# A change to a kernel

A Trainium2 kernel in raw Bass. Each change is traced through the code before it is run; then its result is given, and at the end why.

## The inputs

From the reference program:

~~~python
D_MODEL = 1024
BATCH = 1
SEQ = 256
DEPTH = 1
HG_HEADS = 4
HG_DK = 128
HG_DV = 128
HG_KEY_WIDTH = HG_HEADS * HG_DK
HG_WIDTH = HG_HEADS * HG_DV
HG_CHUNK = 64
MB_HEADS = 8
MB_DH = 64
MB_WIDTH = MB_HEADS * MB_DH
MB_BLOCK = 256
MB_TOPK = 3
MB_QCHUNK = 16
REL_BUCKETS = 32
REL_MAX_DIST = 128
N_GROUPS = 4
EXPERTS_PER_GROUP = 8
N_EXPERTS = N_GROUPS * EXPERTS_PER_GROUP
TOP_K = 2
EXPERT_HIDDEN = 512
MOE_BLOCK = 128
DN_ALPHA = (2.0 * DEPTH) ** 0.25
DN_BETA = (8.0 * DEPTH) ** -0.25
NORM_EPS = 1e-5
IN_SIZES = (HG_KEY_WIDTH, HG_KEY_WIDTH, HG_WIDTH, HG_WIDTH, MB_WIDTH, MB_WIDTH, MB_WIDTH, D_MODEL, D_MODEL)
IN_COLS = sum(IN_SIZES)
DEPTH_2 = 2
FOX_HEADS = 8
FOX_HEAD_DIM = 64
DIFF_HEADS = 4
DIFF_HEAD_DIM = 64
DIFF_V_DIM = 2 * DIFF_HEAD_DIM
FOX_WIDTH = FOX_HEADS * FOX_HEAD_DIM
DIFF_WIDTH = DIFF_HEADS * DIFF_V_DIM
MIX_WIDTH = FOX_WIDTH + DIFF_WIDTH
D_FF = 2816
Q_BLOCK = 128
ROPE_THETA = 10000.0
FFN_RES_WEIGHT = 0.5
IN_COLS_2 = int(sum(IN_SPLITS))
def setup_inputs(seed=0):
    out = dict(first_inputs(seed))
    for name, value in second_inputs(seed + 1).items():
        if name != "x":
            out[name + "_2"] = value
    return out
def setup_inputs(seed=0):
    import zlib
    import numpy as np
    out = dict(_drawn_inputs(seed))
    spreads = {}
    factors = {'lb_logits': 3.875,
     'hg_norm_g': 2.798,
     'rel_bias': 3.114,
     'b_group': 4.058,
     'b_expert': 4.35,
     'ffn1_norm_2': 4.287,
     'lambda_q1_2': 4.528,
     'diff_subln_2': 17.005,
     'ffn2_norm_2': 5.815,
     'final_norm_2': 7.493,
     'mix_norm_2': 2.973,
     'lambda_q2_2': 3.714,
     'lambda_k2_2': 3.305}
    for name, (base, spread) in spreads.items():
        noise = np.random.default_rng([zlib.crc32(name.encode()), seed]).standard_normal(out[name].shape)
        drawn = base * np.exp(spread * noise) if base else spread * noise
        out[name] = __import__('jax').numpy.asarray(drawn.astype(out[name].dtype))
    for name, factor in factors.items():
        out[name] = (out[name] * factor).astype(out[name].dtype)
    return out
~~~

## The kernel

This version passes the check below. Parts that the changes do not touch are left out, as marked.

~~~python
import math
from contextlib import ExitStack
import numpy as np
import concourse.bass as bass
from concourse import mybir
F32 = mybir.dt.float32
F32R = mybir.dt.float32r
I32 = mybir.dt.int32
ALU = mybir.AluOpType
ACT = mybir.ActivationFunctionType
AX = mybir.AxisListType
P = 128
T = 256
TT = T // P
D = 1024
KB = D // P
# ... lines 17 to 19 left out
MB_HEADS = 8
DH = 64
BUCKETS = 32
# ... lines 23 to 25 left out
EXPERTS = GROUPS * PER_GROUP
ROUTED = GROUPS + EXPERTS
TOP_K = 2
# ... lines 29 to 34 left out
PER_SLOT = 24
SLOT = PER_SLOT * P
RING = 8
PLACES = (6, 7, 0, 1, 5)
HI_BUFS = 3
PART_A = 16
FIRST_RAW = 4
VCOLS = 256
V_SLOTS = 4
T_BLOCKS = 36
# ... lines 45 to 50 stand in the diff
WITH_FORGET = MIX_ORDER.index("v2")
FORGET_BANKS = (6, 7)
HEADS_AT = ("d0", "d1", "d2", "d3", "f0", "f1", "f2", "f3")
VALUES_AT = ("v2", "v3", "v0", "v1")
PARTNERS_AFTER = {1: (0, 1), 3: (2,), 4: (3,)}
# ... lines 56 to 62 left out
LAYER_AT = FIRST_SLOTS + MOE_SLOTS
WINDOWS = T // WIN
GROUP = P // WIN
ASSIGNED = T * TOP_K
# ... lines 67 to 69 left out
LOCAL = T
SEEN = (slice(0, P), slice(P, 3 * P))
CONSTS = {"ident": P, "ones": P, "tri": P, "tri_strict": P, "band": SUB * SUB,
          "blk": P // SUB, "one_row": 2 * WIN - 1, "rev_group": GROUPS, "rev_expert": EXPERTS, "bucket": T,
# ... lines 74 to 80 left out
    at, out = 0, {}
# ... lines 82 to 96 left out
    return u % 4 if u < 8 else u % 2
def slot_of_block(i):
    n = i // 3
    return n if n < V_FIRST else n + V_SLOTS
def quarter_at(n):
# ... lines 102 to 114 stand in the diff
FIRST_SPLIT = FIRST_SLOTS + 2 * (THIRDS - 1)
FIRST_H = KB + PAIRS + 2 + KB
class Chain:
    def __init__(self, eng, sem):
        self.eng, self.sem, self.n = eng, sem, 0
# ... lines 120 to 133 left out
def program(nc, x_in, first_w, moe_w, layer_w, consts_in, late_in, iota_in, params_in, rows_in, b_v_in, out):
    ctx = ExitStack()
    with ctx:
        def sb(name, shape, dt=F32):
            return ctx.enter_context(nc.sbuf_tensor(name, shape, dt))
        def overlaid(name, shape, before, parts, after):
            with nc.sbuf_tensor(name, shape, F32) as first:
                pass
            if before:
                sb(f"{name}_before", [P, before])
# ... lines 144 to 146 left out
            return first, *later
        sems = {}
        def S(name):
            if name not in sems:
                sems[name] = ctx.enter_context(nc.semaphore(name))
            return sems[name]
# ... lines 153 to 160 left out
        ring, lo_first, w_hi, lo_last = overlaid("ring", [P, RING, SLOT], 0, {
# ... lines 162 to 170 left out
        meta = sb("meta", [1, 2 * EXPERTS], I32)
# ... lines 172 to 184 left out
        area, hi_front, skip_front, lo_front, hi_back, lo_back, _, h_split, hid_own = overlaid(
# ... lines 186 to 214 left out
        AREA_SLOTS = EXPERT_SLOTS * SLOT
        iota, picked = area[:, AREA_SLOTS:AREA_SLOTS + WINDOWS * P], area[:, AREA_SLOTS + WINDOWS * P:AREA_SLOTS + 10 * P]\
# ... lines 217 to 220 left out
        two = {n: after_sums[:, 4 * T + i * P:4 * T + (i + 1) * P] for i, n in enumerate(("sg", "hid", "hid_t"))}
        pick = after_sums[:, 6 * T:6 * T + TT * WIN].rearrange("p (j n) -> p j n", j=TT)
# ... lines 223 to 233 left out
        forget_masks = (h_t[:, 0:6, :].rearrange("p n t -> p (n t)").rearrange("p (h k) -> p h k", k=3 * P),
                        area[:, AREA - 6 * T:AREA].rearrange("p (h k) -> p h k", k=3 * P))
        gate_pair = three["ffn"].rearrange("p (n s) t -> p n s t", n=2)
        pair_t = (probs_t[:, :, :, :].rearrange("p u j t -> p u (j t)"),
                  three["ffn"].rearrange("p (u j) t -> p u (j t)", u=2))
        scratch = nc.dram_tensor("bias_rows_dram", [8, 2 * T], F32, kind="Internal").ap()
        forget_rows = nc.dram_tensor("forget_rows_dram", [8, T], F32, kind="Internal").ap()
# ... lines 241 to 247 stand in the diff
        def wide_hi(k):
            return lo_last[:, 0, (8 + k) * T:(9 + k) * T] if k < 4 else h_hi[:, k - 4, :]
        def wide_lo(k):
            return lo_last[:, 0, k * T:(k + 1) * T]
# ... lines 252 to 255 left out
        def first_raw(n):
            return ring[:, PLACES[n % FIRST_RAW], :]
        def first_lo(n):
            place = PLACES[n % FIRST_RAW]
# ... lines 260 to 264 left out
        def first_slot_used(eng, n):
            if n < AB_AT:
                eng.wait_ge(S("slot_used"), n + 1)
            elif n < AB_AT + 2:
                eng.wait_ge(S("ab_done"), 3 * (n - AB_AT + 1))
            elif n % 2 == AB_AT % 2:
# ... lines 271 to 278 left out
        def first_width(n):
            return V_SLOTS * KB // 2 * P if V_FIRST <= n < V_FIRST + V_SLOTS else KB * P if n == FIRST_SLOTS - 1 else SLOT
# ... lines 281 to 354 left out
        def slot_width(q):
            n = q % LAYER_SLOTS
            if is_ffn(q):
                n = n if n < MIX_AT else n - FFN2_AT
                return SLOT if n < GU_SLOTS - 1 else PART_A * P if n == GU_SLOTS - 1 else CHUNKS * P
# ... lines 360 to 362 left out
        def lo_of(q):
            place = PLACES[q % len(PLACES)]
# ... lines 365 to 367 left out
        def a_part(q):
            n = q % LAYER_SLOTS
            odd = has_b(q) and (n if n < MIX_AT else n - FFN2_AT) % 2
            return slice(0, KB * P if odd else PART_A * P if has_b(q) else slot_width(q))
        def b_part(q):
            return slice(a_part(q).stop, SLOT)
        EXPERT_SLOT_USED = ("expert_slot0_used", "expert_slot1_used", "expert_slot2_used", "down_done")
# ... lines 375 to 386 stand in the diff
        seen = probs[:, :, :, :].rearrange("p u j t -> p u (j t)")[:, :, 0:3 * P]
        seen_t = probs_t[:, :, :, :].rearrange("p u j t -> p u (j t)")[:, :, 0:3 * P]
# ... lines 389 to 396 stand in the diff
            for n in range(FIRST_SLOTS):
                if n == 0:
                    for i, landed in enumerate(third_landed):
                        cols = slice(THIRD * i, THIRD * (i + 1))
                        sp.dma_start(first_raw(0)[:, cols], first_w[0][:, cols]).then_inc(landed, 16)
                    sp.dma_start(params[:], params_in).then_inc(S("params_loaded"), 16)
                    continue
                if n == 2:
                    sp.dma_start(rows[:], rows_in).then_inc(S("tables_loaded"), 16)
                    sp.dma_start(consts[:], consts_in).then_inc(S("tables_loaded"), 16)
                if n >= FIRST_RAW:
                    first_slot_used(sp, n - FIRST_RAW)
                sp.dma_start(first_raw(n), first_w[n]).then_inc(layer_full[n % FIRST_RAW], 16)
                if n == V_FIRST:
                    everywhere = bass.AP(tensor=b_v_in.tensor, offset=0, ap=[[0, P], [1, V_SLOTS * VCOLS]])
                    sp.dma_start(b_v, everywhere).then_inc(S("tables_loaded"), 16)
# ... lines 413 to 439 stand in the diff
            settled(sp)
            for q in range(LAYERS * LAYER_SLOTS):
                at = q % len(PLACES)
                if q == len(PLACES) - 1:
                    sp.wait_ge(S("moe_done"), 1)
                elif q >= len(PLACES):
                    slot_consumed(sp, q - len(PLACES))
                cols = slice(0, slot_width(q))
                sp.dma_start(ring[:, PLACES[at], cols], layer_w[q][:, cols]).then_inc(layer_full[at], 16)
                layer, n = divmod(q - len(PLACES), LAYER_SLOTS)
                for i in PARTNERS_AFTER.get(n - MIX_AT, ()):
                    pair = slice(2 * i, 2 * i + 2)
                    sp.wait_ge(S("qk_read"), PAIRED * layer + i + 1)
                    for b in range(P // 32):
                        to, of = slice(32 * b, 32 * b + 32), slice(32 * (b ^ 1), 32 * (b ^ 1) + 32)
                        sp.dma_start(partner[to, pair, :], qk[of, pair, :]).then_inc(partner_landed[i % 2], 16)
                if layer >= 0 and n - MIX_AT == SPREAD_AFTER:
                    sp.wait_ge(S("ncum_ready"), layer + 1)
                    sp.dma_start(forget_rows, ncum[0:8, :]).then_inc(S("ncum_stored"), 16)
                    sp.wait_ge(S("ncum_stored"), 16 * (layer + 1))
                    sp.wait_ge(S("rope_done"), 4 * (layer + 1))
                    for i in range(2):
                        src = bass.AP(tensor=forget_rows.tensor, offset=4 * i * T, ap=[[0, P], [T, 4], [1, T]])
                        sp.dma_start(forget_masks[i][:, :, P:3 * P], src).then_inc(S(f"forget_landed{i}"), 16)
            for p in range(PAIRS):
                pair = slice(2 * p, 2 * p + 2)
                sp.wait_ge(S("h_made"), p + 1)
                sp.dma_start(out[:, pair, :], h_t[:, pair, :]).then_inc(S("stored"), 16)
            sp.wait_ge(S("stored"), 16 * PAIRS)
        @block.gpsimd
        def _(pool):
# ... lines 471 to 477 left out
            pool.dma_start(copies, bass.AP(tensor=scratch.tensor, offset=0, ap=[[0, P], [1, rows_of]]))\
                .then_inc(S("bias_moved"), 16)
            pool.wait_ge(S("bias_moved"), 2 * 16)
            src = bass.AP(tensor=copies.tensor, offset=P - 1, ap=[[rows_of - 1, P], [2 * T, MB_HEADS], [1, LOCAL]])
            pool.dma_start(bias, src).then_inc(S("bias_moved"), 16)
# ... lines 483 to 490 left out
            def normalised(layer, n):
                pool.wait_ge(S("pair_recip_ready"), 8 * layer + n + 1)
                first = 2 * (n % 2)
# ... lines 494 to 509 left out
            def scaled(layer, f):
                for c in range(CHUNKS):
                    n = CHUNKS * (2 * layer + f) + c
                    pool.wait_ge(S("gate_scaled"), n + 1)
                    up = gate_pair[:, n % 2, 1, :]
                    pool.tensor_tensor(up, up, stat[:, 3, :], ALU.mult).then_inc(S("up_scaled"), 1)
# ... lines 516 to 528 left out
            for p in range(PAIRS):
                pair = slice(2 * p, 2 * p + 2)
# ... lines 531 to 548 left out
        def _(pe):
            def half(bank, i, parts=P):
# ... lines 551 to 557 left out
            def second_norm_sums():
                for p in range(PAIRS):
                    pe.wait_ge(S("x_updates"), PAIRS + p + 1)
                    for k in (2 * p, 2 * p + 1):
                        last = pe.matmul(half(0, 0), ones, x_t[:, k, :], start=k == 0, stop=k == KB - 1)
                last.then_inc(S("sum_ready"), 1)
# ... lines 564 to 569 left out
                for i in range(2):
                    pe.wait_ge(S("folded"), 3 + i)
                    for k in (4 + 2 * i, 5 + 2 * i):
                        for j in range(TT):
                            last = pe.matmul(ps[1][:, j:j + 1], h_t[:, k, j * P:(j + 1) * P], ones[:, 0:1],
                                             start=i == j == 0 and k == 4, stop=k == KB - 1, skip_group_check=True)
                last.then_inc(S("sum_ready"), 1)
# ... lines 577 to 591 left out
            def score(n):
# ... lines 593 to 596 left out
                for j in range(TT):
                    for unit in range(2):
                        rows_of = slice(DH * unit, DH * (unit + 1))
                        last = pe.matmul(ps[2 + unit][:, SEEN[j]], mq[rows_of, n, j * P:(j + 1) * P],
                                         mk[rows_of, n, 0:(j + 1) * P], start=True, stop=True)
                last.then_inc(S("score_done"), 1)
            def turn(n):
# ... lines 604 to 606 left out
                for unit in range(2):
                    for i in range(3):
                        last = pe.transpose(ps[6 + unit][:, i * P:(i + 1) * P],
                                            seen[:, 2 * (n % 2) + unit, i * P:(i + 1) * P], ident)
                last.then_inc(S("turned"), 1)
            def values(n):
# ... lines 613 to 618 left out
                for i in range(TT):
                    for unit in range(2):
                        at = 512 + (2 * n + unit) * DH
                        last = pe.matmul(ps[5][DH * unit:DH * (unit + 1), i * P:T], vtok[:, i, at:at + DH],
                                         seen_t[:, unit, i * T:(i + 1) * T - i * P], start=i == 0, stop=i == TT - 1,
                                         skip_group_check=True)
                last.then_inc(S("o_ready"), 1)
            pe.wait_ge(S("x_loaded"), 16)
            def diagonal(d):
                pe.wait_ge(S("band_p_ready"), d + 1)
                for h in range(HG_HEADS):
                    last = pe.matmul(ps[4][WIN * h:WIN * (h + 1), 0:T], const("one_row")[:, WIN - 1 - d:2 * WIN - 1 - d],
                                     band_p[:, d % 2, h, :], start=d == 0, stop=d == SUB - 1)
                last.then_inc(S("band_done"), 1)
            def turn_band():
                pe.wait_ge(S("band_rows_ready"), 1)
                for j in range(TT):
                    last = pe.transpose(ps[4][:, j * P:(j + 1) * P], band_rows[:, j * P:(j + 1) * P], ident)
                last.then_inc(S("band_turned"), 1)
            def level(m):
# ... lines 639 to 644 left out
                for h in range(HG_HEADS):
                    if m == 3:
                        last = pe.matmul(ps[7][:, h * P:(h + 1) * P], k_hg[:, h, 0:P], q_hg[:, h, P:T],
                                         start=True, stop=True)
                    for j in range(TT if m < 3 else 0):
                        late_t = q_hg[:, h, j * P:(j + 1) * P].rearrange("p (c two l) -> p c two l", two=2, l=n)[:, :, 1, :]
                        at = (2 * h + j) * (P // 2)
                        last = pe.matmul(ps[(2, 3, 6)[m]][:, at:at + P // 2].rearrange("p (c l) -> p c l", l=n),
                                         k_hg[:, h, j * P:(j + 1) * P], late_t, start=True, stop=True)
                last.then_inc(S("level_done"), 1)
            def hg_out():
# ... lines 656 to 658 left out
                for h in range(HG_HEADS):
# ... lines 660 to 662 left out
                    last = pe.matmul(ps[bank][:, h % 2 * T + P:(h % 2 + 1) * T], vtok[:, 1, h * P:(h + 1) * P],
                                     hg_scores[:, h, 2, :], start=False, stop=True, skip_group_check=True)
                last.then_inc(S("hg_o_ready"), 1)
            def hg_sums():
                pe.wait_ge(S("hg_sq_ready"), 1)
                for n in range(HG_HEADS * TT):
                    last = pe.matmul(ps[3][:, n:n + 1], sq[:, n // 2, n % 2 * P:(n % 2 + 1) * P], ones[:, 0:1],
                                     start=True, stop=True)
                last.then_inc(S("hg_sum_ready"), 1)
            def hg_factors():
                pe.wait_ge(S("factor_ready"), 1)
                for n in range(HG_HEADS * TT):
                    last = pe.matmul(ps[6 + n // 4][:, n % 4 * P:(n % 4 + 1) * P],
                                     diff_stat[:, n:n + 1].to_broadcast([P, P]), ident, start=True, stop=True)
                last.then_inc(S("factor_spread"), 1)
# ... lines 678 to 810 left out
            for j in range(2, KB):
# ... lines 812 to 815 left out
                for k in range(KB):
                    last = out_block(j, k)
                if j % 2:
                    last.then_inc(S("wide_done"), 1)
                elif j == 6:
                    last.then_inc(S("slot_used"), 1)
# ... lines 822 to 829 left out
            pe.matmul(half(0, 0), ones, x_t[:, KB - 1, :], start=False, stop=True).then_inc(S("sum_ready"), 1)
# ... lines 831 to 855 left out
            for j in range(TT):
                for k in range(KB):
                    last = pe.transpose(ps[4 + 2 * j + k // 4][:, k % 4 * P:(k % 4 + 1) * P],
                                        h_t[:, k, j * P:(j + 1) * P], ident)
            last.then_inc(S("x_tok_done"), 1)
# ... lines 861 to 878 left out
            def combine(start, told=None):
                for side in range(2):
                    for g in range(GROUP):
                        rows_of = slice(WIN * g, WIN * (g + 1))
                        m = pe.matmul(half(4 + g, side), y[rows_of, side, :], share_t[rows_of, :],
# ... lines 884 to 893 stand in the diff
            pe.wait_ge(S("combine_zero"), 1)
# ... lines 895 to 905 stand in the diff
                    settled(pe)
                    for j in range(TT):
                        for g in range(GROUP):
                            m = pe.matmul(ps[2][WIN * g:WIN * (g + 1), 0:T], pick[:, j, :],
                                          x_tok[:, j, T * g:T * (g + 1)], start=j == 0, stop=j == TT - 1)
                    m.then_inc(S("picked_done"), 1)
                    pe.wait_ge(S("picked_ready"), before + w + 1)
                    settled(pe)
                    for side in range(2):
                        m = pe.transpose(ps[1][:, P * (1 + side):P * (2 + side)], picked[:, side, :], ident)
                    m.then_inc(S("picked_turned"), 1)
# ... lines 917 to 923 stand in the diff
                                          start=k == 0, stop=k == KB - 1)
                        if k == 2:
                            m.then_inc(S("expert_slot0_used"), 1)
                        elif k == 5:
                            m.then_inc(S("expert_slot1_used"), 1)
                    m.then_inc(S("up_done"), 1)
                    pe.wait_ge(S("y_ready"), before + w + 1)
# ... lines 931 to 934 left out
                    m.then_inc(S("share_turned"), 1)
                    pe.wait_ge(S("hid_ready"), before + w + 1)
                    settled(pe)
                    pe.transpose(ps[1][:, 0:P], two["hid"], ident).then_inc(S("hid_turned"), 1)
# ... lines 939 to 945 stand in the diff
                                          start=k == 0, stop=k == 3)
                        if k == 0:
                            m.then_inc(S("expert_slot2_used"), 1)
                    m.then_inc(S("down_done"), 1)
            with pe.Fori(0, ROUNDS) as turn:
# ... lines 951 to 957 stand in the diff
            def norm_sum(value):
                pe.wait_ge(S("sq_summed"), value - 1)
                pe.matmul(half(norm_bank(value), 0), ones, sq[:, 0, :], start=True, stop=True).then_inc(S("sum_ready"), 1)
            def weight_product(out_ap, q, at, b_hi, b_lo, start, stop, **flags):
                return product(out_ap, hi_of(q)[:, at:at + P], lo_of(q)[:, at:at + P], b_hi, b_lo,
# ... lines 963 to 975 left out
            def swiglu(layer, f):
# ... lines 977 to 980 left out
                def gate_up(c):
# ... lines 982 to 984 left out
                    elif value > 1 and first_bank == norm_bank(value):
                        pe.wait_ge(S("var_ready"), 3 + value)
                    elif value == 1 and first_bank == 4:
# ... lines 988 to 1010 left out
                def down(j):
# ... lines 1012 to 1030 left out
            def mixer(layer):
# ... lines 1032 to 1038 left out
                def project(u):
# ... lines 1040 to 1046 left out
                    for part, k in sorted(order, key=lambda n: n[1]) if u == 0 else order:
# ... lines 1048 to 1051 left out
                        first = part == k == 0 if u == 0 else k == 0
# ... lines 1053 to 1095 left out
                def turn(n):
# ... lines 1097 to 1201 left out
        def _(act):
# ... lines 1203 to 1206 left out
            def squares(waited, value):
                for p in range(PAIRS):
                    act.wait_ge(S(waited), PAIRS * (value - 1) + p + 1)
                    settled(act)
                    pair = slice(2 * p, 2 * p + 2)
                    act.activation(sq[:, pair, :], x_t[:, pair, :], ACT.Square).then_inc(S("sq_ready"), 1)
# ... lines 1213 to 1227 left out
            def split_hi(n):
                act.wait_ge(layer_full[n % FIRST_RAW], 16 * (n // FIRST_RAW + 1))
                if n >= HI_BUFS:
                    first_slot_used(act, n - HI_BUFS)
                if n < 2:
                    for i in range(THIRDS):
                        if n == 0:
                            act.wait_ge(third_landed[i], 16)
# ... lines 1236 to 1250 left out
            def copy_levels():
                act.wait_ge(S("level_done"), 4)
                act.wait_ge(S("intra_ready"), 1)
                for m in range(3):
                    n = SUB << m
                    src = ps[(2, 3, 6)[m]][:, :].rearrange("p (h j c l) -> p h j c l", h=4, j=TT, l=n)
# ... lines 1257 to 1267 left out
            def evacuate(u):
# ... lines 1269 to 1274 left out
                for side in range(2):
                    b = BLOCK_ORDER[i + side]
                    src, by = ps[bank][:, side * T:(side + 1) * T], param("b_in", b)
# ... lines 1278 to 1298 left out
            def hg_hi(i):
                act.wait_ge(S("hg_normed"), i + 1)
                pair = slice(2 * i, 2 * i + 2)
                act.copy(hi_front[:, pair, :], h_t[:, pair, :]).then_inc(S("h_hi_ready"), 1)
# ... lines 1303 to 1392 left out
            with act.Fori(0, EXPERTS) as e:
                packed = act.value_load(meta[0:1, bass.ds(e, 1)], min_val=1,
                                        max_val=16 * (EXPERTS + ASSIGNED // WIN) + WINDOWS)
                before, passes = packed // 16, packed % 16
                with act.Fori(0, passes) as w:
                    act.wait_ge(S("picked_done"), before + w + 1)
                    settled(act)
                    act.copy(picked, ps[2][:, 0:T].rearrange("p (s n) -> p s n", s=2)).then_inc(S("picked_ready"), 1)
                    act.wait_ge(S("up_done"), before + w + 1)
                    settled(act)
                    act.activation(two["sg"], ps[0][:, 0:P], ACT.Silu).then_inc(S("moe_silu"), 1)
                    act.wait_ge(S("share_turned"), before + w + 1)
                    settled(act)
                    act.copy(share_t, ps[2][:, T:2 * T]).then_inc(S("share_t_ready"), 1)
                    act.wait_ge(S("down_done"), before + w + 1)
                    settled(act)
                    act.copy(y, ps[3][:, 0:T].rearrange("p (s n) -> p s n", s=2)).then_inc(S("y_ready"), 1)
            act.copy(lbs[:, 0:1], lbs[:, 4:5]).then_inc(S("moe_done"), 1)
# ... lines 1411 to 1417 stand in the diff
                act.copy(hi_of(q)[:, cols], ring[:, PLACES[q % len(PLACES)], cols]).then_inc(S("hi_a_ready"), 1)
            def hi_b(q):
                if has_b(q) and q < LAYERS * LAYER_SLOTS:
                    cols = b_part(q)
                    act.copy(hi_of(q)[:, cols], ring[:, PLACES[q % len(PLACES)], cols]).then_inc(S("hi_b_ready"), 1)
# ... lines 1423 to 1428 left out
            def square(p):
                pair = slice(2 * p, 2 * p + 2)
                act.activation(sq[:, pair, :], x_t[:, pair, :], ACT.Square).then_inc(S("sq_ready"), 1)
# ... lines 1432 to 1512 left out
            def mixer(layer):
                at = LAYER_SLOTS * layer + MIX_AT
                value = 3 * layer + 2
                def evacuate(u):
# ... lines 1517 to 1519 left out
                    for j in range(TT):
                        src = ps[FORGET_BANKS[j]][:, 0:VCOLS] if u == WITH_FORGET else \
# ... lines 1522 to 1544 left out
                def diff_root(i):
                    pair = h_t[:, 2 * i:2 * i + 2, :]
# ... lines 1547 to 1625 left out
        def _(dve):
# ... lines 1627 to 1631 left out
            def scores_in(n):
# ... lines 1633 to 1636 left out
                first = 2 * (n % 2)
# ... lines 1638 to 1647 left out
            def reciprocals(n):
                dve.wait_ge(S("exp_ready"), n + 1)
                first = 2 * (n % 2)
# ... lines 1651 to 1701 left out
            def rms_factor(value):
                dve.wait_ge(S("sum_ready"), 4 + value)
                ts(stat[:, 1, :], half_of(norm_bank(value)), 1.0 / D, EPS, ALU.mult, ALU.add).then_inc(S("var_ready"), 1)
# ... lines 1705 to 1739 left out
            def factor_of_tokens(bank, sums, n):
                dve.wait_ge(S("sum_ready"), sums)
                ts(r_tok[:], ps[bank][:, 0:TT], 1.0 / D, EPS, ALU.mult, ALU.add).then_inc(S("var_ready"), 1)
# ... lines 1743 to 1747 left out
            def second_norm():
# ... lines 1749 to 1751 left out
                for p in range(PAIRS):
                    pair = x_t[:, 2 * p:2 * p + 2, :]
                    stt(pair, over(ps[0][:, 0:T], 2), -1.0 / D, pair, ALU.mult, ALU.add).then_inc(S("centred"), 1)
# ... lines 1755 to 1760 left out
                ts(r_tok[:], ps[1][:, 0:TT], 1.0 / D, EPS, ALU.mult, ALU.add).then_inc(S("var_ready"), 1)
# ... lines 1762 to 1783 left out
            def residual_scaled(p):
                pair = x_t[:, 2 * p:2 * p + 2, :]
                tt(pair, pair, over(stat[:, 2, :], 2), ALU.mult).then_inc(S("scaled"), 1)
# ... lines 1787 to 1891 left out
            def hg_norm(i):
# ... lines 1893 to 1896 left out
                tt(h_t[:, pair, :], grow[:, pair, :], halves(6 + i), ALU.mult).then_inc(S("hg_normed"), 1)
# ... lines 1898 to 2001 left out
            for p in range(PAIRS):
                pair = x_t[:, 2 * p:2 * p + 2, :]
                stt(pair, over(ps[0][:, 0:T], 2), -1.0 / D, pair, ALU.mult, ALU.add).then_inc(S("centred"), 1)
# ... lines 2005 to 2014 left out
            ts(r_tok[:], ps[1][:, 0:TT], 1.0 / D, EPS, ALU.mult, ALU.add).then_inc(S("var_ready"), 1)
# ... lines 2016 to 2081 left out
            dve.tensor_copy(meta[0:1, 0:EXPERTS], packed_f).then_inc(S("meta_ready"), 1)
            dve.wait_ge(S("iota_loaded"), 16)
            dve.wait_ge(S("meta_ready"), 1)
            with dve.Fori(0, EXPERTS) as e:
                packed = dve.value_load(meta[0:1, bass.ds(e, 1)], min_val=1,
                                        max_val=16 * (EXPERTS + ASSIGNED // WIN) + WINDOWS)
                before, passes_r = packed // 16, packed % 16
                with dve.Fori(0, passes_r) as w:
                    first = nc.s_assert_within(w * P, 0, (WINDOWS - 1) * P,
# ... lines 2091 to 2100 left out
                    dve.wait_ge(S("picked_turned"), before + w + 1)
# ... lines 2102 to 2106 left out
                    dve.wait_ge(S("moe_silu"), before + w + 1)
                    settled(dve)
                    tt(two["hid"], two["sg"], ps[0][:, P:2 * P], ALU.mult).then_inc(S("hid_ready"), 1)
                    dve.wait_ge(S("hid_turned"), before + w + 1)
# ... lines 2111 to 2121 left out
            def swiglu(layer, f):
# ... lines 2123 to 2131 left out
                for c in range(CHUNKS):
# ... lines 2133 to 2135 left out
                    both, sg, hid = gate_pair[:, n % 2], gate_pair[:, n % 2, 0, :], gate_pair[:, n % 2, 1, :]
                    tt(both, bank[:, first_bank:first_bank + 2, 0:T], both, ALU.add).then_inc(S("halves_summed"), 1)
# ... lines 2138 to 2174 left out
            def mixer(layer):
# ... lines 2176 to 2182 left out
                def rope(i):
                    dve.wait_ge(partner_landed[i % 2], 4 * 16 * (2 * layer + i // 2 + 1))
                    pair, other = qk[:, 2 * i:2 * i + 2, :], partner[:, 2 * i:2 * i + 2, :]
                    own.mark(tt(other, other, over(late("sin"), 2), ALU.mult))
                    own(tt(pair, pair, over(late("cos"), 2), ALU.mult))
                    tt(pair, pair, other, ALU.add).then_inc(S("rope_done"), 1)
                def forget_mask(n):
                    i, first = (n - 4) // 2, n % 2 * 2
# ... lines 2191 to 2196 left out
                def scores_in(n):
# ... lines 2198 to 2202 left out
                    first = 2 * (n % 2)
# ... lines 2204 to 2215 left out
                def reciprocals(n):
                    dve.wait_ge(S("pair_exp_ready"), PAIRED * layer + n + 1)
                    first = 2 * (n % 2)
# ... lines 2219 to 2232 left out
                def diff_reciprocal(i):
                    dve.wait_ge(S("od_std_ready"), 2 * layer + i + 1)
                    pair = h_t[:, 2 * i:2 * i + 2, :]
                    own(dve.reciprocal(pair, pair))
                def diff_norm(i):
                    pair = slice(2 * i, 2 * i + 2)
# ... lines 2239 to 2342 left out
            for p in range(PAIRS):
                pair = h_t[:, 2 * p:2 * p + 2, :]
                tt(pair, pair, over(ps[0][:, T:2 * T], 2), ALU.mult).then_inc(S("h_made"), 1)
def constant_tables():
# ... lines 2347 to 2349 left out
    half = BUCKETS // 2
# ... lines 2351 to 2358 left out
    tables = {
# ... lines 2360 to 2366 left out
        "full": np.tile(WIN * np.arange(1, WINDOWS) + 0.5, (P, 1)),
        "lam_init": np.tile(np.array([[v, 1.0 - v] for v in init]).reshape(1, -1), (P, 1)),
    }
    inv = (1.0 / (np.float32(10000.0) ** (np.arange(0, DH, 2, dtype=np.float32) / np.float32(DH)))).astype(np.float32)
    angle = np.concatenate([t.astype(np.float32)[:, None] * inv[None, :]] * 2, axis=1)
# ... lines 2372 to 2375 left out
    iota = np.tile((1 + WIN * np.arange(WINDOWS)[:, None, None] + np.arange(WIN)[None, None, :]
                    + np.zeros((1, GROUP, 1))).reshape(1, WINDOWS * P), (P, 1))
    pack = lambda names, of: np.concatenate([np.asarray(of[n], np.float32) for n in names], axis=1)
    return pack(CONSTS, tables), pack(("cos", "sin", "causal"), late), iota.astype(np.float32)
def sub_blocks(w):
    k, n = w.shape
    return w.reshape(k // P, P, n // P, P).transpose(1, 2, 0, 3)
def flat(*parts):
    return np.concatenate([p.reshape(P, -1) for p in parts], axis=1)
def slots(a, n):
    full = np.zeros((P, n * SLOT), np.float32)
    full[:, :a.shape[1]] = a
    return full.reshape(P, n, SLOT).transpose(1, 0, 2)
def token_major(w):
    out = []
    for v in range(w.shape[1] // VCOLS):
        part = w[:, v * VCOLS:(v + 1) * VCOLS].reshape(KB, P, VCOLS).transpose(1, 0, 2)
        out.append(slots(flat(part), 1))
    return np.concatenate(out)
def columns(v):
    return v.reshape(-1, P).T
FORGET = slice(3 * MB_HEADS * DH, 3 * MB_HEADS * DH + 8)
def layouts(i):
    w, b = i["w_in"][0], i["b_in"][0]
    at = {}
    first = 0
    for name, n in (("q", 512), ("f", 512), ("v", 512), ("g", 512), ("mq", 512), ("mk", 512), ("mv", 512),
                    ("ga", 1024), ("gb", 1024)):
        at[name] = slice(first, first + n)
        first += n
    early, later = ("q", "f", "g"), ("mq", "mk", "ga", "gb")
    blocks = slots(flat(*[sub_blocks(w[:, at[n]]) for n in ("q", "f", "mq", "mk", "g", "ga", "gb")]), T_BLOCKS // 3)
    value_slots = token_major(np.concatenate([w[:, at["v"]], w[:, at["mv"]]], axis=1))
    ab = np.concatenate([sub_blocks(i["w_proj_a"][0]), sub_blocks(i["w_proj_b"][0])], axis=2)
    router = np.concatenate([i["w_group"][0], i["w_expert"][0]], axis=1).reshape(KB, P, ROUTED).transpose(1, 0, 2)
# ... lines 2411 to 2421 stand in the diff
        for first, name in ((0, "ffn1"), (FFN2_AT, "ffn2")):
            gu, down = i[f"{name}_w_gate_up_2"][n], i[f"{name}_w_down_2"][n]
            gate_up = np.stack([sub_blocks(gu[:, :D_FF]), sub_blocks(gu[:, D_FF:])], axis=2)
            layer_w[at_n + first:at_n + first + GU_SLOTS] = slots(flat(gate_up), GU_SLOTS)
            by_block = down.reshape(CHUNKS, P, KB, P).transpose(1, 2, 0, 3)
            for j in range(KB):
                layer_w[at_n + first + GU_SLOTS + j] = slots(flat(by_block[:, j]), 1)[0]
# ... lines 2429 to 2432 left out
        w_out = i["w_out_2"][n].reshape(KB, P, D)
        m = at_n + MIX_AT
        for u, (what, j) in enumerate(MIX_ORDER):
            j = int(j)
            if u == WITH_FORGET:
                both = np.concatenate([dv[:, (j - 2) * VCOLS:(j - 1) * VCOLS], w2[:, FORGET]], axis=1)
                layer_w[m + u] = slots(flat(both.reshape(KB, P, VCOLS + 8).transpose(1, 0, 2)), 1)[0]
                continue
            layer_w[m + u] = v[j] if what == "v" else slots(flat(heads[what][0][:, j], heads[what][1][:, j]), 1)[0]
        for j, ks in enumerate(((4, 5), (6, 7), (0, 1), (2, 3))):
            layer_w[m + LAYER_UNITS + j] = slots(flat(*[w_out[k] for k in ks]), 1)[0]
    b_in = np.concatenate([columns(b[at[n]]) for n in early + later], axis=1)
    rel = np.zeros((P, MB_HEADS), np.float32)
    rel[:BUCKETS] = i["rel_bias"]
    per_layer = []
    for n in range(LAYERS):
        lam = np.zeros((P, 4), np.float32)
        for c, name in enumerate(("lambda_q1_2", "lambda_k1_2", "lambda_q2_2", "lambda_k2_2")):
# ... lines 2451 to 2459 left out
    x = i["x"][0].T.reshape(KB, P, T).transpose(1, 0, 2)
    consts, late, iota = constant_tables()
    late = np.concatenate([late] + [np.tile(i["forget_bias_2"].reshape(1, -1), (P, 1))], axis=1)
    return {"x": x, "first_w": first_w, "moe_w": moe_w, "layer_w": layer_w, "consts": consts, "late": late,
# ... lines 2464 to 2476 left out
~~~

## The check

Each version is built for the chip and then run in the instruction-level simulator with its race detector on. The run must end, and the outputs must be finite and agree with the reference within bounds. A version can fail by a data race, a semaphore race, a deadlock, NaN or inf, wrong values, a read of memory that it has not written, or a refusal by the build. The simulator fills memory that was never written with NaN and refuses most reads of bytes that still belong to an earlier tile. The race detector takes semaphore waits and drains, with what follows from them, as order. Queue order serves between TensorE's matmuls and transposes, except in the row-tile case below; on another engine it does not order a compute instruction's write after an earlier compute instruction's read, whatever the distance. It also counts as data races, when nothing orders them, two engines on one PSUM bank and 32-partition quadrant, reads included; two matmuls from different row tiles of one tiling mode into one bank and quadrant; and two Pool instructions in which different Q7 cores both read or both write the same 16 partitions, the cores being counted from each operand's start partition. A wait on an engine's compute instruction covers its earlier compute instructions. Most reads of SBUF or PSUM bytes last written under another tensor's name are refused, padding included.

## Change 1, to the kernel above

~~~diff
--- before.py
+++ after.py
@@ -45,6 +45,7 @@
 FIRST_SLOTS = 16 + 6
 EXPERT_SLOTS = 4
 MOE_SLOTS = EXPERTS * EXPERT_SLOTS
+EXPERT_PAIRS = EXPERT_SLOTS // 2
 WIN = 32
 PAIRED = 8
 MIX_ORDER = ("d0", "d1", "v2", "d2", "d3", "f0", "f1", "v3", "f2", "f3", "v0", "v1")
@@ -102,13 +103,11 @@
     return 4 + n // 4, n % 4
 BAND_AT = [quarter_at(n) for n in (4, 5, 9, 10, 13, 15, 16, 18, 19, 24, 25, 28, 31, 32, 35, 36)]
 AB_AT, OUT_AT = 16, 64
-MOE_RING = (0, 1, 6, 7, 5, 3, 4, 2)
+MOE_RING = (0, 1, 6, 7, 2, 3, 4, 5)
 EXPERT_SETS = 3
-AREA_FULL = (0, 2, 1, 3)
 ROUNDS = EXPERTS // EXPERT_SETS
 LAST_EXPERTS = EXPERTS % EXPERT_SETS
 FIRST_FULL = [len(range(i, FIRST_SLOTS, FIRST_RAW)) if i < FIRST_RAW else 1 for i in range(len(PLACES))]
-LAYER_FULL = [n + (ROUNDS if i < EXPERT_SLOTS else 0) for i, n in enumerate(FIRST_FULL)]
 THIRDS = 3
 FIRST_UNREAD = 8
 THIRD = SLOT // THIRDS
@@ -241,7 +240,6 @@
         copies = nc.dram_tensor("bias_copies_dram", [P, MB_HEADS * 2 * T], F32, kind="Internal").ap()
         bank = ctx.enter_context(nc.psum_tensor("bank", [P, 8, 512], F32))
         ps = [bank[:, i, :] for i in range(8)]
-        ring_full = [S(f"ring_full{i}") for i in range(RING)]
         partner_landed = [S("even_partner_landed"), S("odd_partner_landed")]
         def gate_rows(b):
             return one["gates"][:, b, :] if b < 8 else one["gates_mid"][:, b - 8, :] if b < 12 else f_hg[:, b - 12, :]
@@ -375,12 +373,15 @@
         def settled(eng):
             eng.sem_inc(S("waits_passed"), 1)
         layer_full = [S(f"layer_full{i}") for i in range(len(PLACES))]
-        moe_full = ring_full + [layer_full[i] for i in AREA_FULL]
-        third_landed = layer_full[0], layer_full[4], ring_full[RING - 1]
+        pair_full = [S(f"pair_full{i}") for i in range(EXPERT_SETS * EXPERT_PAIRS)]
+        third_landed = layer_full[0], layer_full[4], S("last_third_landed")
         def moe_slot(m):
             return ring[:, MOE_RING[m], :] if m < RING else area[:, (m - RING) * SLOT:(m - RING + 1) * SLOT]
-        def moe_fills(m):
-            return 16 * FIRST_FULL[AREA_FULL[m - RING]] if m >= RING else 16 * (m == RING - 1)
+        def moe_pair(i):
+            if 2 * i < RING:
+                first = MOE_RING[2 * i]
+                return ring[:, first:first + 2, :].rearrange("p a n -> p (a n)")
+            return area[:, (2 * i - RING) * SLOT:(2 * i + 2 - RING) * SLOT]
         diff_stat = ffs[:, 3, 0, :]
         first_bias = negb_tile[:, 4:12]
         ones, ident = const("ones"), const("ident")
@@ -389,8 +390,9 @@
         block = ctx.enter_context(nc.Block())
         @block.sync
         def _(sp):
-            def fill(m, src):
-                sp.dma_start(moe_slot(m), src).then_inc(moe_full[m], 16)
+            def fill(m):
+                half = slice(m % 2 * SLOT, (m % 2 + 1) * SLOT)
+                sp.dma_start(moe_slot(m), moe_w[m // 2][:, half]).then_inc(pair_full[m // 2], 16)
             def slot_of(w, at):
                 return w[bass.ds(at, 1)].rearrange("a p n -> (a p) n")
             sp.dma_start(x_t[:], x_in).then_inc(S("x_loaded"), 16)
@@ -413,27 +415,39 @@
             sp.wait_ge(S("mixed_ready"), KB)
             sp.wait_ge(S("hi_a_ready"), first_split(FIRST_SLOTS - 2))
             for m in (RING, RING + 1, RING + 3):
-                fill(m, moe_w[m])
+                fill(m)
             for m, n in ((0, 18), (1, 19), (5, 19), (2, 20), (6, 20), (4, 21), (7, 21)):
                 first_slot_used(sp, n)
-                fill(m, moe_w[m])
-            fill(RING + 2, moe_w[RING + 2])
+                fill(m)
+            fill(RING + 2)
             sp.wait_ge(S("logits_done"), 2)
-            fill(3, moe_w[3])
+            fill(3)
             sp.wait_ge(S("meta_ready"), 1)
-            def refill(done, held, source):
-                before = sp.value_load(meta[0:1, bass.ds(EXPERTS + done + 1, 1)], min_val=1,
-                                       max_val=EXPERTS + ASSIGNED // WIN)
-                for i in range(EXPERT_SLOTS):
-                    sp.wait_ge(S(EXPERT_SLOT_USED[i]), before)
-                    fill(EXPERT_SLOTS * held + i, source(i))
+            def passes_until(done):
+                return sp.value_load(meta[0:1, bass.ds(EXPERTS + done + 1, 1)], min_val=1,
+                                     max_val=EXPERTS + ASSIGNED // WIN)
+            def refill(done, held, source, pairs=EXPERT_PAIRS):
+                before = passes_until(done)
+                for i in range(pairs):
+                    sp.wait_ge(S(EXPERT_SLOT_USED[2 * i + 1]), before)
+                    pair = EXPERT_PAIRS * held + i
+                    sp.dma_start(moe_pair(pair), source(i)).then_inc(pair_full[pair], 16)
+                return before
             with sp.Fori(0, ROUNDS - 1) as turn:
                 for held in range(EXPERT_SETS):
                     done = EXPERT_SETS * turn + held
-                    refill(done, held, lambda i: slot_of(moe_w, EXPERT_SLOTS * (done + EXPERT_SETS) + i))
+                    refill(done, held, lambda i: slot_of(moe_w, EXPERT_PAIRS * (done + EXPERT_SETS) + i))
             for held in range(LAST_EXPERTS):
                 done = EXPERTS - LAST_EXPERTS - EXPERT_SETS + held
-                refill(done, held, lambda i: moe_w[EXPERT_SLOTS * (done + EXPERT_SETS) + i])
+                source = lambda i: moe_w[EXPERT_PAIRS * (done + EXPERT_SETS) + i]
+                if held < LAST_EXPERTS - 1:
+                    refill(done, held, source)
+                    continue
+                before = refill(done, held, source, EXPERT_PAIRS - 1)
+                pair = EXPERT_PAIRS * (held + 1) - 1
+                for i, landed in enumerate((pair_full[pair], S("last_slot_full"))):
+                    sp.wait_ge(S(EXPERT_SLOT_USED[EXPERT_SLOTS - 2 + i]), before)
+                    sp.dma_start(moe_slot(2 * pair + i), source(EXPERT_PAIRS - 1)[:, i * SLOT:(i + 1) * SLOT])                        .then_inc(landed, 16)
             before = sp.value_load(meta[0:1, 2 * EXPERTS - 1:2 * EXPERTS], min_val=1,
                                    max_val=EXPERTS + ASSIGNED // WIN)
             sp.wait_ge(S("down_done"), before)
@@ -884,10 +898,13 @@
                                       start=start and side == 0, stop=True, skip_group_check=True)
                         if told and side:
                             m.then_inc(S(told), 1)
-            def expert_weights(n0, at, turn):
-                m = n0 + at // SLOT
-                if at % SLOT < D:
-                    pe.wait_ge(moe_full[m], moe_fills(m) + 16 + 16 * turn)
+            def expert_weights(held, at, turn, last):
+                m = EXPERT_SLOTS * held + at // SLOT
+                if last and at // SLOT == EXPERT_SLOTS - 1:
+                    if at % SLOT < D:
+                        pe.wait_ge(S("last_slot_full"), 16)
+                elif at % (2 * SLOT) < D:
+                    pe.wait_ge(pair_full[m // 2], 32 + 16 * turn)
                     settled(pe)
                 return moe_slot(m)[:, at % SLOT:at % SLOT + D]
             pe.wait_ge(S("x_tok_ready"), 1)
@@ -895,11 +912,10 @@
             combine(True)
             keep_clock(3, 0)
             pe.wait_ge(S("meta_ready"), 1)
-            def expert(turn, held):
+            def expert(turn, held, last=False):
                 packed = pe.value_load(meta[0:1, bass.ds(EXPERT_SETS * turn + held, 1)], min_val=1,
                                        max_val=16 * (EXPERTS + ASSIGNED // WIN) + WINDOWS)
                 before, passes = packed // 16, packed % 16
-                n0 = EXPERT_SLOTS * held
                 with pe.Fori(0, passes) as w:
                     pe.wait_ge(S("share_t_ready"), before + w + 1)
                     pe.wait_ge(S("select_ready"), before + w + 1)
@@ -917,7 +933,7 @@
                     pe.wait_ge(S("picked_t_ready"), before + w + 1)
                     settled(pe)
                     for k in range(KB):
-                        weights = expert_weights(n0, k * D, turn)
+                        weights = expert_weights(held, k * D, turn, last)
                         tokens = picked_t[:, k % 2, k // 2 * WIN:(k // 2 + 1) * WIN]
                         for g in range(GROUP):
                             m = pe.matmul(ps[0][WIN * g:WIN * (g + 1), 0:T], tokens, weights[:, T * g:T * (g + 1)],
@@ -939,7 +955,7 @@
                     pe.wait_ge(S("hid_t_ready"), before + w + 1)
                     settled(pe)
                     for k in range(4):
-                        weights = expert_weights(n0, (KB + k) * D, turn)
+                        weights = expert_weights(held, (KB + k) * D, turn, last)
                         tokens = two["hid_t"][:, k * WIN:(k + 1) * WIN]
                         for g in range(GROUP):
                             m = pe.matmul(ps[3][WIN * g:WIN * (g + 1), 0:T], tokens, weights[:, T * g:T * (g + 1)],
@@ -951,7 +967,7 @@
                 for held in range(EXPERT_SETS):
                     expert(turn, held)
             for held in range(LAST_EXPERTS):
-                expert(ROUNDS, held)
+                expert(ROUNDS, held, held == LAST_EXPERTS - 1)
             pe.wait_ge(S("moe_done"), 1)
             combine(False, "wide_done")
             second_norm_sums()
@@ -1411,7 +1427,7 @@
             def hi_a(q):
                 if q >= LAYERS * LAYER_SLOTS:
                     return
-                act.wait_ge(layer_full[q % len(PLACES)], 16 * (LAYER_FULL[q % len(PLACES)] + q // len(PLACES) + 1))
+                act.wait_ge(layer_full[q % len(PLACES)], 16 * (FIRST_FULL[q % len(PLACES)] + q // len(PLACES) + 1))
                 if q >= HI_BUFS:
                     slot_consumed(act, q - HI_BUFS)
                 cols = a_part(q)
@@ -2411,11 +2427,12 @@
     first_w = np.concatenate([
         blocks[:V_FIRST], value_slots[list(V_ORDER)], blocks[V_FIRST:],
         slots(flat(ab, sub_blocks(i["w_out"][0]), router), 6)])
-    moe_w = np.empty((MOE_SLOTS, P, SLOT), np.float32)
+    moe_w = np.empty((MOE_SLOTS // 2, P, 2 * SLOT), np.float32)
     for e in range(EXPERTS):
         up = i["w_gate_up"][0, e].reshape(KB, P, 2, GROUP, P).transpose(1, 0, 3, 2, 4)
         down = i["w_down"][0, e].reshape(4, P, D).transpose(1, 0, 2)
-        moe_w[4 * e:4 * e + 4] = slots(flat(up, down), 4)
+        both = flat(up, down).reshape(P, EXPERT_PAIRS, 2 * SLOT)
+        moe_w[EXPERT_PAIRS * e:EXPERT_PAIRS * (e + 1)] = both.transpose(1, 0, 2)
     layer_w = np.empty((LAYERS * LAYER_SLOTS, P, SLOT), np.float32)
     for n in range(LAYERS):
         at_n = n * LAYER_SLOTS
~~~

### Trace

1. The hunks in diff order:
 - `EXPERT_PAIRS = 2` is added.
 - `MOE_RING` exchanges the places of m=4 and m=7 (5 and 2 become 2 and 5). `AREA_FULL` and `LAYER_FULL` go.
 - The eight `ring_full` semaphores go. Six `pair_full` arrive, with `last_third_landed` and `last_slot_full`.
 - `moe_pair` gives a two-slot view of `ring` or `area`.
 - `fill` takes half of a `moe_w` pair row.
 - `refill` moves pairs, and the very last pair goes as two single slots.
 - `expert_weights` waits once per pair, with a `last` branch.
 - `hi_a` uses `FIRST_FULL`.
 - `moe_w` becomes (64, 128, 6144).

2. Host layout and source indices. `up` has 8*2*4*128 = 8192 columns and `down` has 4*1024 = 4096, together 12288 = 2*6144, so `reshape(P, EXPERT_PAIRS, 2 * SLOT)` divides exactly with no padding. Expert e owns rows 2e and 2e+1. The initial `moe_w[m // 2][:, half]` for m=0..11 reads rows 0..5, which are experts 0, 1 and 2. In the loop, `EXPERT_PAIRS * (done + EXPERT_SETS) + i` runs from 6 (turn 0, held 0) through 32 (turn 4, held 1, done 13, i 0) to 59 (turn 8, held 2, i 1). The tail has done 27 and 28, so it reads rows 60, 61, 62 and 63. Every row is in bounds and goes to the right expert.

3. Are the paired destinations contiguous and equal to the slots read? Pair 0 is m=0,1 at ring 0,1. Pair 1 is m=2,3 at ring 6,7. Pair 2 is m=4,5 at ring 2,3. Pair 3 is m=6,7 at ring 4,5. Each is `first:first+2` in ascending order. Pairs 4 and 5 are area columns 0:6144 and 6144:12288, within `AREA_SLOTS`. The view `"p a n -> p (a n)"` merges adjacent free dimensions and leaves the partitions in dim 0, as the Trainium skill's page "SBUF — State Buffer" requires. PE reads through `ring` and `area`, the names the DMAs write.

4. Does exchanging ring 2 and ring 5 overwrite something still in use at the first fills? The list has `(4, 21), (7, 21)`: both old and new versions fill these two places only after `first_slot_used(sp, 21)`. Its branch for n=21 is left out, but the same threshold guarded both places before, and the two entries are adjacent. m=5 (ring 3), m=6 (ring 4) and m=0..3 keep place and wait. The exchange therefore removes no protection.

5. Initial counts. Each of the two half fills adds 16, so a pair reaches 32 only when both have landed. PE waits `pair_full[m // 2], 32 + 16 * turn`. At turn 0 this needs the full 32, so partial completions of one DMA cannot stand in for the other. The page "DMA: Bandwidth & Descriptors" warns of a shared semaphore whose intermediate value is waited for; here the awaited value is the sum of everything outstanding.

6. Could a refill add to a pair before the earlier wait passed? That would need an expert with no pass. `packed` is loaded with `min_val=1` for every expert, and `passes_until(0)`, the count before expert 1, is at least 1. The "full" table has WINDOWS-1 thresholds, which suits one pass plus those exceeded, and the bound `EXPERTS + ASSIGNED // WIN` also suits one pass per expert. The computing lines are left out. With a pass, PE waits before it increments the used semaphore.

7. Refill guards. Pair i waits `EXPERT_SLOT_USED[2 * i + 1]`. For i=0 this is `expert_slot1_used`, incremented at k=5 by the last of the four group matmuls; k=0..5 are exactly the six 1024-column blocks of a pair. For i=1 it is `down_done`, after blocks 6..11. `before` counts all passes through expert `done`, so no repeated pass can still read the pair or repeat its wait. PE starts and completes matmuls in program order, as the page "TensorE: Matmul & The Clock Gate" states, so the increment covers the earlier reads.

8. Loop counts by hand:
 - Turn 0: 32. Turn 1 waits 48, and pair p has had one refill: 48. Turn 5 waits 112 = 32+80.
 - Turn 9 waits 176. The refills of turns 0..8 give 32+144 = 176, the set in `area` included, which gets no more.
 - `expert(ROUNDS, 0)` is expert 30: it waits 192 on pairs 0 and 1; the refill at done 27 makes 192.
 - `expert(ROUNDS, 1, True)` is expert 31: it waits 192 on pair 2 at k=0, and the call with `pairs=1` gives it.

9. Suspicion: is the split last pair counted wrongly? `pair = 2*2-1 = 3`. For i=0 SP waits `expert_slot2_used`, then writes `moe_slot(6)` from columns 0:3072 of row 63 and adds 16 to `pair_full[3]`: 176 to 192. PE at k=6 has at//SLOT = 2, so the `elif` sees 6144 % 6144 = 0 and waits 192. At k=9, at//SLOT = 3 and at%SLOT = 0, so it waits `last_slot_full` 16, which the DMA into `moe_slot(7)` supplies. k=10 and 11 follow in program order. `expert_slot2_used` fires at down-loop k=0, block 8, the last of slot 2, after expert 28's wait of 176 at block 6. The counts close.

10. The `last` branch has no `settled(pe)`. That function is only `eng.sem_inc(S("waits_passed"), 1)`, and no printed line waits on it. `diagonal`, `turn_band` and `hg_sums` put a matmul straight after a wait, and the wait itself orders the DMA before the matmul.

11. Deadlock? SP refills in the order done = 0, 1, 2, ..., the order in which PE runs experts. Each refill needs only passes of an expert whose own fill came three experts earlier. For done 28, the last slot waits for `down_done` of expert 28, whose data was refilled at done 25. No cycle appears. m=3 is filled after `logits_done`, which precedes `meta_ready`.

12. Handover to the layer phase. The wait on `meta[2*EXPERTS-1]` is the count through expert 30, so ring 6, 7, 0, 1 are free for q=0..3. Expert 31 still uses ring 2..5, and q=4 into place 5 waits `moe_done`, which ACT raises after `down_done` of the last pass. The exchange keeps ring 5 inside expert 31's set, so this guard still covers it.

13. `hi_a` thresholds. Without the area fills `layer_full` keeps the first-phase counts: i=0 has n=0 (its first third), 4, ..., 20 = 6; i=1 has 6; i=2 and i=3 have 5; i=4 has one third = 1. The first layer load brings `16 * (FIRST_FULL + 1)`. The removed ROUNDS was the ten fills per area slot, one initial and nine refills, now on `pair_full`. Thus 112, 112, 96, 96 and 32 are met exactly.

14. `third_landed[2]` becomes a dedicated semaphore, incremented once by 16, and the printed ACT wait is 16 through the tuple. Semaphores: eight removed, six plus two added, so the total is unchanged. SBUF gains nothing. A 24 KiB row per partition is an ordinary DMA shape, far from the 65,535 descriptor limit.

15. Weighing: no fault was found on the printed lines. The riskiest new access is the split final pair, where ring 4 and ring 5 are refilled separately. It is closed by `pe.wait_ge(S("last_slot_full"), 16)` together with 192 on `pair_full[3]`. What remains is a left-out use of a removed name, or a builder rule on an unseen line. The forecast is a pass.

Verdict before the run: it passes the check (chance of passing: 90 in 100).

### Result

The version passed the check. It also gave the right result on a Trainium2 chip.

## Why change 1 passed

A near version failed with a semaphore race:

~~~text
SemaphoreRace: PE (I-3277) waits for semaphore $102 layer_full0 >= 112, which can be met by SP (I-253) (incremented it to 112) and also by SP (I-271) (incremented it to 128): on hardware the wait may pass after either.
~~~

From that version to this one (the hunks that bear on the fault; 2 others are left out):

~~~diff
--- before.py
+++ after.py
@@ -376,5 +375,4 @@
         layer_full = [S(f"layer_full{i}") for i in range(len(PLACES))]
         pair_full = [S(f"pair_full{i}") for i in range(EXPERT_SETS * EXPERT_PAIRS)]
-        last_full = layer_full[0:EXPERT_SLOTS]
         third_landed = layer_full[0], layer_full[4], S("last_third_landed")
         def moe_slot(m):
@@ -429,17 +427,11 @@
                 return sp.value_load(meta[0:1, bass.ds(EXPERTS + done + 1, 1)], min_val=1,
                                      max_val=EXPERTS + ASSIGNED // WIN)
-            def refill(done, held, source):
+            def refill(done, held, source, pairs=EXPERT_PAIRS):
                 before = passes_until(done)
-                for i in range(EXPERT_PAIRS):
+                for i in range(pairs):
                     sp.wait_ge(S(EXPERT_SLOT_USED[2 * i + 1]), before)
                     pair = EXPERT_PAIRS * held + i
                     sp.dma_start(moe_pair(pair), source(i)).then_inc(pair_full[pair], 16)
-            def refill_last(done, held):
-                before = passes_until(done)
-                for i in range(EXPERT_SLOTS):
-                    sp.wait_ge(S(EXPERT_SLOT_USED[i]), before)
-                    m = EXPERT_SLOTS * (EXPERTS - 1) + i
-                    half = slice(m % 2 * SLOT, (m % 2 + 1) * SLOT)
-                    sp.dma_start(moe_slot(EXPERT_SLOTS * held + i), moe_w[m // 2][:, half]).then_inc(last_full[i], 16)
+                return before
             with sp.Fori(0, ROUNDS - 1) as turn:
                 for held in range(EXPERT_SETS):
@@ -448,8 +440,13 @@
             for held in range(LAST_EXPERTS):
                 done = EXPERTS - LAST_EXPERTS - EXPERT_SETS + held
+                source = lambda i: moe_w[EXPERT_PAIRS * (done + EXPERT_SETS) + i]
                 if held < LAST_EXPERTS - 1:
-                    refill(done, held, lambda i: moe_w[EXPERT_PAIRS * (done + EXPERT_SETS) + i])
-                else:
-                    refill_last(done, held)
+                    refill(done, held, source)
+                    continue
+                before = refill(done, held, source, EXPERT_PAIRS - 1)
+                pair = EXPERT_PAIRS * (held + 1) - 1
+                for i, landed in enumerate((pair_full[pair], S("last_slot_full"))):
+                    sp.wait_ge(S(EXPERT_SLOT_USED[EXPERT_SLOTS - 2 + i]), before)
+                    sp.dma_start(moe_slot(2 * pair + i), source(EXPERT_PAIRS - 1)[:, i * SLOT:(i + 1) * SLOT])                        .then_inc(landed, 16)
             before = sp.value_load(meta[0:1, 2 * EXPERTS - 1:2 * EXPERTS], min_val=1,
                                    max_val=EXPERTS + ASSIGNED // WIN)
@@ -904,7 +901,7 @@
             def expert_weights(held, at, turn, last):
                 m = EXPERT_SLOTS * held + at // SLOT
-                if last:
+                if last and at // SLOT == EXPERT_SLOTS - 1:
                     if at % SLOT < D:
-                        pe.wait_ge(last_full[at // SLOT], 16 * (FIRST_FULL[at // SLOT] + 1))
+                        pe.wait_ge(S("last_slot_full"), 16)
                 elif at % (2 * SLOT) < D:
                     pe.wait_ge(pair_full[m // 2], 32 + 16 * turn)
~~~

The likeliest place to break was expert 31. SP's four layer loads after it wait only on `S("down_done")` up to `meta[0:1, 2 * EXPERTS - 1:2 * EXPERTS]`, the count through expert 30, so loads q=0 to 3 may run before PE has waited for expert 31's weights.

The near version landed expert 31 on `last_full = layer_full[0:EXPERT_SLOTS]`, and PE waited for `16 * (FIRST_FULL[at // SLOT] + 1)`, which is 112 for slot 0. The message shows SP I-253 bringing `layer_full0` to 112 and I-271 to 128. By that count I-271 is the q=0 layer load, the next increment of that semaphore in the printed code.

This version gives expert 31 `pair_full[2]`, `pair_full[3]` and `last_slot_full`. Nothing adds to `pair_full[2]` or `pair_full[3]` after 192, or to `last_slot_full` after 16, so repeated passes are safe too. The two halves of the last pair are waited for separately and can be in flight together, so here `pe.wait_ge(S("last_slot_full"), 16)` has its own semaphore.

The rule is the message's: a wait must not be one that either of two increments can meet. The Trainium skill's DMA page adds that two DMAs in flight on one semaphore can fill a count early. The near version on a chip: not run.

The trace in hindsight. Steps 8, 9 and 12 together decided it. Step 8 gives expert 31's first pair 192 on `pair_full[2]`, in place of the wait that raced, step 9 gives the split pair its own thresholds, 192 and 16, and step 12 shows that loads q=0 to 3 wait only for expert 30. Step 13 takes the MoE fills off `layer_full`, but the trace does not say that sharing it with those loads would race.

Step 4 rested on the left-out branch of `first_slot_used`, and step 6 on the left-out lines that make `packed`. The pass settles both doubts for the simulated inputs. Step 10's missing `settled(pe)` is harmless here.

To carry over. When DMA fills move to other semaphores, list for each final wait every later increment of that semaphore, and check that each is ordered after the wait or after the increments that the wait counted, above all where the next phase starts loading before the last consumer has waited.
